# Staggering the normalisation and hi/lo split of the transposed activations across ScalarE and VectorE in the first value-projection loop

A Trainium2 kernel in Tile, reviewed for correctness before it was run.

## The reference

~~~python
import math
import jax, jax.numpy as jnp
from jax import lax
import numpy as np
D_MODEL = 2048
BATCH = 1
SEQ = 512
DEPTH = 1
D_MIX = D_MODEL
ATTN_WIDTH = D_MIX // 2
CONV_WIDTH = D_MIX - ATTN_WIDTH
HEAD_DIM = 128
N_ATTN_HEADS = ATTN_WIDTH // HEAD_DIM
CONV_KERNEL = 31
Q_BLOCK = 128
RMS_EPS = 1e-6
LN_EPS = 1e-5
IN_SPLITS = [ATTN_WIDTH, 2 * ATTN_WIDTH, 3 * ATTN_WIDTH, 4 * ATTN_WIDTH,
             4 * ATTN_WIDTH + CONV_WIDTH, 4 * ATTN_WIDTH + 2 * CONV_WIDTH]
D_IN = 4 * ATTN_WIDTH + 3 * CONV_WIDTH
kernel_name = "hybrid_stickbreak_conformer_layer"
def _rmsnorm(x, g):
    xf = x.astype(jnp.float32)
    y = xf * lax.rsqrt(jnp.mean(xf * xf, axis=-1, keepdims=True) + RMS_EPS)
    return (y * g.astype(jnp.float32)).astype(x.dtype)
def _layernorm(x, g, b):
    xf = x.astype(jnp.float32)
    mu = jnp.mean(xf, axis=-1, keepdims=True)
    var = jnp.mean(jnp.square(xf - mu), axis=-1, keepdims=True)
    y = (xf - mu) * lax.rsqrt(var + LN_EPS)
    return (y * g.astype(jnp.float32) + b.astype(jnp.float32)).astype(x.dtype)
def _stick_breaking_attention(q, k, v):
    B, S, H, D = q.shape
    n_blk = S // Q_BLOCK
    scale = 1.0 / math.sqrt(D)
    kh = k.transpose(0, 2, 1, 3)
    vh = v.transpose(0, 2, 1, 3)
    qb = q.reshape(B, n_blk, Q_BLOCK, H, D).transpose(1, 0, 3, 2, 4)
    starts = jnp.arange(n_blk, dtype=jnp.int32) * Q_BLOCK
    key_pos = jnp.arange(S, dtype=jnp.int32)
    def one_block(args):
        qblk, t0 = args
        z = jnp.einsum('bhqd,bhkd->bhqk', qblk, kh,
                       preferred_element_type=jnp.float32) * scale
        q_pos = t0 + jnp.arange(Q_BLOCK, dtype=jnp.int32)
        causal = key_pos[None, :] < q_pos[:, None]
        log_1m_beta = jnp.where(causal, -jax.nn.softplus(z), 0.0)
        suffix = lax.cumsum(log_1m_beta, axis=3, reverse=True) - log_1m_beta
        log_a = jax.nn.log_sigmoid(z) + suffix
        a = jnp.where(causal, jnp.exp(log_a), 0.0).astype(vh.dtype)
        o = jnp.einsum('bhqk,bhkd->bhqd', a, vh, preferred_element_type=jnp.float32)
        return o.astype(vh.dtype)
    out = lax.map(one_block, (qb, starts))
    return out.transpose(1, 0, 3, 2, 4).reshape(B, S, H * D)
def _conformer_conv(u, g_glu, conv_w, conv_b, ln_g, ln_b, w_pw2, b_pw2):
    h = u * jax.nn.sigmoid(g_glu)
    C = h.shape[-1]
    h = lax.conv_general_dilated(
        h, conv_w.astype(h.dtype), window_strides=(1,),
        padding=[(CONV_KERNEL - 1, 0)],
        dimension_numbers=('NWC', 'WIO', 'NWC'),
        feature_group_count=C) + conv_b
    h = _layernorm(h, ln_g, ln_b)
    h = jax.nn.silu(h)
    return h @ w_pw2 + b_pw2
def setup_inputs(seed: int = 0) -> dict:
    key = jax.random.key(seed)
    ks = jax.random.split(key, 11)
    x = jax.random.normal(ks[0], (BATCH, SEQ, D_MODEL), jnp.float32)
    g_pre = 1.0 + 0.02 * jax.random.normal(ks[1], (D_MODEL,), jnp.float32)
    w_in = jax.random.normal(ks[2], (D_MODEL, D_IN), jnp.float32) * D_MODEL ** -0.5
    conv_w = jax.random.normal(ks[3], (CONV_KERNEL, 1, CONV_WIDTH), jnp.float32) * CONV_KERNEL ** -0.5
    conv_b = 0.02 * jax.random.normal(ks[4], (CONV_WIDTH,), jnp.float32)
    ln_g = 1.0 + 0.02 * jax.random.normal(ks[5], (CONV_WIDTH,), jnp.float32)
    ln_b = 0.02 * jax.random.normal(ks[6], (CONV_WIDTH,), jnp.float32)
    w_pw2 = jax.random.normal(ks[7], (CONV_WIDTH, CONV_WIDTH), jnp.float32) * CONV_WIDTH ** -0.5
    b_pw2 = 0.02 * jax.random.normal(ks[8], (CONV_WIDTH,), jnp.float32)
    w_out = jax.random.normal(ks[9], (D_MIX, D_MODEL), jnp.float32) * D_MIX ** -0.5
    g_post = 1.0 + 0.02 * jax.random.normal(ks[10], (D_MODEL,), jnp.float32)
    return {"x": x, "g_pre": g_pre, "w_in": w_in, "conv_w": conv_w, "conv_b": conv_b,
            "ln_g": ln_g, "ln_b": ln_b, "w_pw2": w_pw2, "b_pw2": b_pw2,
            "w_out": w_out, "g_post": g_post}
def reference(x, g_pre, w_in, conv_w, conv_b, ln_g, ln_b, w_pw2, b_pw2, w_out, g_post):
    B, S, _ = x.shape
    for _layer in range(DEPTH):
        h = _rmsnorm(x, g_pre)
        proj = h @ w_in
        q, k, v, z_att, u, g_glu, z_conv = jnp.split(proj, IN_SPLITS, axis=-1)
        q = q.reshape(B, S, N_ATTN_HEADS, HEAD_DIM)
        k = k.reshape(B, S, N_ATTN_HEADS, HEAD_DIM)
        v = v.reshape(B, S, N_ATTN_HEADS, HEAD_DIM)
        y_att = _stick_breaking_attention(q, k, v) * jax.nn.silu(z_att)
        y_conv = _conformer_conv(u, g_glu, conv_w, conv_b, ln_g, ln_b,
                                 w_pw2, b_pw2) * jax.nn.silu(z_conv)
        y = jnp.concatenate([y_att, y_conv], axis=-1) @ w_out
        x = x + _rmsnorm(y, g_post)
    return x
_drawn_inputs = setup_inputs
def setup_inputs(seed=0):
    import zlib
    import numpy as np
    out = dict(_drawn_inputs(seed))
    spreads = {}
    factors = {'conv_b': 2.804, 'ln_g': 4.752, 'ln_b': 5.604, 'b_pw2': 3.722, 'g_post': 4.055}
    for name, (base, spread) in spreads.items():
        noise = np.random.default_rng([zlib.crc32(name.encode()), seed]).standard_normal(out[name].shape)
        drawn = base * np.exp(spread * noise) if base else spread * noise
        out[name] = __import__('jax').numpy.asarray(drawn.astype(out[name].dtype))
    for name, factor in factors.items():
        out[name] = (out[name] * factor).astype(out[name].dtype)
    return out
~~~

## The kernel before

This version passed the check below.

~~~python
import math
from collections import deque
from contextlib import ExitStack, nullcontext
from functools import partial
import concourse.bass as bass
import concourse.tile as tile
from concourse import mybir
from concourse._compat import with_exitstack
from concourse.masks import make_identity
F32 = mybir.dt.float32
F32R = mybir.dt.float32r
AF = mybir.ActivationFunctionType
ALU = mybir.AluOpType
P = 128
S = 512
D = 2048
KT = D // P
NT = S // P
WID = 1024
CT = WID // P
NH = 8
TAPS = 31
RMS_EPS = 1e-6
LN_EPS = 1e-5
QK_SCALE = 1.0 / math.sqrt(128.0)
LN_EXP = "natural_log_exp_and_others"
C_Q, C_K, C_V, C_ZA, C_U, C_G, C_ZC = (i * WID for i in range(7))
Z_OFF = {3: 0, 2: 512, 0: 896, 1: 1024}
A_OFF = {0: 0, 1: 512, 3: 896, 2: 1024}
ZW = 1280
SOFTMAX_TICKS, SPLIT_TICKS = 4, 2
LATER = 300
SUMS_FROM = 8
@with_exitstack
def hybrid_layer(
    ctx: ExitStack,
    tc: tile.TileContext,
    x: bass.AP,
    g_pre: bass.AP,
    w_in: bass.AP,
    conv_w: bass.AP,
    conv_b: bass.AP,
    ln_g: bass.AP,
    ln_b: bass.AP,
    w_pw2: bass.AP,
    b_pw2: bass.AP,
    w_out: bass.AP,
    g_post: bass.AP,
    out: bass.AP,
):
    nc = tc.nc
    xf = x.flatten_outer_dims()
    of = out.flatten_outer_dims()
    const = ctx.enter_context(tc.tile_pool(name="const", bufs=1))
    act8 = ctx.enter_context(tc.tile_pool(name="act8", bufs=8))
    raws = ctx.enter_context(tc.tile_pool(name="raws", bufs=2))
    his = ctx.enter_context(tc.tile_pool(name="his", bufs=2))
    los = ctx.enter_context(tc.tile_pool(name="los", bufs=2))
    t2p = ctx.enter_context(tc.tile_pool(name="t2p", bufs=32))
    small = ctx.enter_context(tc.tile_pool(name="small", bufs=4))
    dram = ctx.enter_context(tc.tile_pool(name="dram", bufs=1, space=bass.MemoryType.DRAM))
    mmp = ctx.enter_context(tc.tile_pool(name="mmp", bufs=4, space=bass.MemoryType.PSUM))
    start = ExitStack()
    trp = start.enter_context(tc.tile_pool(name="trp", bufs=4, space=bass.MemoryType.PSUM))
    early = start.enter_context(tc.tile_pool(name="early", bufs=1))
    att = ExitStack()
    def t2(name, dt=F32):
        return t2p.tile([P, S], dt, tag="t2", name=name)
    def late(name, dt=F32):
        return late_pool.tile([P, S], dt, tag="late", name=name)
    def mm(name):
        return mmp.tile([P, S], F32, tag="mm", name=name)
    def f32(ap):
        return ap.bitcast(F32)
    def split(hi, lo, src, scale=None):
        if scale is None:
            nc.scalar.activation(hi, src, AF.Copy)
            nc.vector.tensor_tensor(out=lo, in0=src, in1=f32(hi), op=ALU.subtract)
        else:
            nc.scalar.activation(hi, src, AF.Copy, scale=scale)
            nc.vector.scalar_tensor_tensor(
                out=lo, in0=src, scalar=scale, in1=f32(hi), op0=ALU.mult, op1=ALU.subtract
            )
    def rsqrt_table(y, v):
        nc.scalar.activation(y, v, AF.Ln)
        nc.scalar.activation(y, y, AF.Exp, scale=-0.5)
    def rsqrt_step(y, v, t):
        if v.shape[1] == 1:
            nc.vector.scalar_tensor_tensor(
                out=t, in0=y, scalar=v, in1=y, op0=ALU.mult, op1=ALU.mult
            )
        else:
            nc.vector.tensor_tensor(out=t, in0=y, in1=y, op=ALU.mult)
            nc.vector.tensor_tensor(out=t, in0=t, in1=v, op=ALU.mult)
        nc.vector.tensor_scalar(out=t, in0=t, scalar1=-0.5, scalar2=1.5, op0=ALU.mult, op1=ALU.add)
        nc.vector.tensor_tensor(out=y, in0=y, in1=t, op=ALU.mult)
    def rsqrt(y, v, t):
        rsqrt_table(y, v)
        rsqrt_step(y, v, t)
    nc.scalar.preload_act_table_set(LN_EXP)
    ident = const.tile([P, P], F32, name="ident")
    make_identity(nc, ident)
    mean_f = const.tile([P, 1], F32, name="mean_f")
    nc.gpsimd.memset(mean_f, 1.0 / WID)
    mean_w = const.tile([P, P], F32R, name="mean_w")
    nc.gpsimd.tensor_copy(mean_w, mean_f.to_broadcast([P, P]))
    xts = [[t2(f"x{m}_{j}") for j in range(4)] for m in range(NT)]
    def load_x(m, j):
        nc.sync.dma_start(xts[m][j], xf[m * P : (m + 1) * P, j * S : (j + 1) * S])
    h_hi = [act8.tile([P, 4, S], F32R, tag="act", name=f"h_hi{j}") for j in range(4)]
    h_lo = [act8.tile([P, 4, S], F32R, tag="act", name=f"h_lo{j}") for j in range(4)]
    g_rows = early.tile([KT, P], F32, name="g_rows")
    g_col = const.tile([P, KT], F32, name="g_col")
    def turn_g():
        ps = trp.tile([P, S], F32, tag="tr", name="g_ps")
        nc.tensor.transpose(ps[:, :KT], g_rows, ident[:KT, :KT])
        nc.vector.tensor_copy(g_col, ps[:, :KT])
    NV = TAPS + 4
    V_CB, V_LG, V_LB, V_PB = TAPS, TAPS + 1, TAPS + 2, TAPS + 3
    vec = const.tile([P, CT, NV], F32, name="vec")
    rows = early.tile([NV, WID], F32, name="rows")
    def load_vectors():
        nc.sync.dma_start(rows[0:TAPS, :], conv_w.rearrange("k o c -> (k o) c"))
        for i, src in ((V_CB, conv_b), (V_LG, ln_g), (V_LB, ln_b), (V_PB, b_pw2)):
            nc.sync.dma_start(rows[i : i + 1, :], src[None, :])
    def turn_vectors():
        ps = trp.tile([P, S], F32, tag="tr", name="vec_ps")
        for c in range(CT):
            nc.tensor.transpose(
                ps[:, c * NV : (c + 1) * NV], rows[:, c * P : (c + 1) * P], ident[:NV, :NV],
            )
        nc.vector.tensor_copy(
            vec, ps[:, : CT * NV].rearrange("p (c v) -> p c v", v=NV)
        )
    sums = [small.tile([P, 4], F32, tag="ss", name=f"ss{m}") for m in range(NT)]
    def square(m, j, eng=None):
        junk = t2(f"junk{m}_{j}")
        total = sums[m][:, j : j + 1]
        if eng is None:
            nc.scalar.activation(junk, xts[m][j], AF.Square, accum_out=total)
        else:
            eng.tensor_tensor_reduce(
                out=junk, in0=xts[m][j], in1=xts[m][j], scale=1.0, scalar=0.0,
                op0=ALU.mult, op1=ALU.add, accum_out=total,
            )
    roots = {}
    def root_table(m):
        v = small.tile([P, 1], F32, tag="v", name=f"v{m}")
        y = small.tile([P, 1], F32, tag="y", name=f"y{m}")
        nc.vector.reduce_sum(out=v, in_=sums[m], axis=mybir.AxisListType.X)
        nc.vector.tensor_scalar(
            out=v, in0=v, scalar1=1.0 / D, scalar2=RMS_EPS, op0=ALU.mult, op1=ALU.add
        )
        rsqrt_table(y, v)
        roots[m] = y, v
    def root(m):
        y, v = roots[m]
        rsqrt_step(y, v, small.tile([P, 1], F32, tag="t", name=f"t{m}"))
        return y
    whole = {}
    def turn_x(m, j):
        ps = trp.tile([P, S], F32, tag="tr", name=f"xT{m}_{j}")
        for i in range(4):
            cs = slice(i * P, (i + 1) * P)
            nc.tensor.transpose(ps[:, cs], xts[m][j][:, cs], ident)
        if m == 0:
            whole[j] = early.tile([P, 4, S], F32, tag="whole", bufs=3, name=f"xw{j}")
        src = ps.rearrange("p (i t) -> p i t", i=4)
        ms = slice(m * P, (m + 1) * P)
        hi, lo = h_hi[j][:, :, ms], h_lo[j][:, :, ms]
        nc.scalar.activation(hi, src, AF.Copy)
        nc.scalar.copy(whole[j][:, :, ms], src)
        nc.vector.tensor_tensor(out=lo, in0=src, in1=f32(hi), op=ALU.subtract)
    rbc = []
    def broadcast_roots():
        ps = trp.tile([P, S], F32, tag="tr", name="r_ps")
        for m in range(NT):
            wide = t2(f"rw{m}")[:, :P]
            nc.vector.tensor_copy(wide, roots[m][0].to_broadcast([P, P]))
            nc.tensor.transpose(ps[:, m * P : (m + 1) * P], wide, ident)
        rbc.append(t2("rbc"))
        nc.scalar.copy(rbc[0], ps)
    def norm(k):
        x = whole[k // 4][:, k % 4, :]
        nc.vector.scalar_tensor_tensor(
            out=x, in0=x, scalar=g_col[:, k : k + 1], in1=rbc[0], op0=ALU.mult, op1=ALU.mult
        )
        split(h_hi[k // 4][:, k % 4, :], h_lo[k // 4][:, k % 4, :], x)
    floor = [0]
    def stream(src, kn, name, ahead=2000):
        ahead = min(ahead, tc.cur_priority - floor[0])
        with tc.high_priority(offset=ahead) if ahead > 0 else nullcontext():
            raw, hi, lo = fetch(src, kn, name)
            split(hi, lo, raw)
        return hi, lo
    def fetch(src, kn, name):
        n = src.shape[1]
        raw = raws.tile([P, kn, n], F32, tag="raw", name=f"r_{name}")
        hi = his.tile([P, kn, n], F32R, tag="hi", name=f"h_{name}")
        lo = los.tile([P, kn, n], F32R, tag="lo", name=f"l_{name}")
        nc.sync.dma_start(raw, src.rearrange("(k p) c -> p k c", p=P))
        return raw, hi, lo
    steps = []
    latest = [None]
    class Step:
        def __init__(self, load, units):
            self.load, self.units = load, units
    def mm3(ps, w, a, first, last):
        (wh, wl), (ah, al) = w, a
        nc.tensor.matmul(ps, wh, ah, start=first, stop=False)
        nc.tensor.matmul(ps, wh, al, start=False, stop=False)
        latest[0] = nc.tensor.matmul(ps, wl, ah, start=False, stop=last).ins
    def h_at(k, lo=0, hi=S):
        return h_hi[k // 4][:, k % 4, lo:hi], h_lo[k // 4][:, k % 4, lo:hi]
    def pair(c0, post, name):
        ps = {}
        def unit(half, i):
            def go(w):
                hi, lo = w
                if half == 0:
                    ps[i] = mm(f"{name}_{i}")
                cs = slice(i * P, (i + 1) * P)
                for k in range(8):
                    mm3(
                        ps[i], (hi[:, k, cs], lo[:, k, cs]), h_at(half * 8 + k),
                        half == 0 and k == 0, half == 1 and k == 7,
                    )
                if half == 1:
                    post(i, ps[i])
            return go
        for half in range(2):
            src = w_in[half * 1024 : (half + 1) * 1024, c0 : c0 + 256]
            steps.append(Step(
                lambda src=src, half=half: stream(src, 8, f"{name}{half}"),
                [unit(half, 0), unit(half, 1)],
            ))
    bgq = deque()
    sig, conv = {}, {}
    def post_g(c):
        def post(i, ps):
            sig[c + i] = t2(f"sig{c + i}")
            nc.scalar.activation(sig[c + i], ps, AF.Sigmoid)
        return post
    def post_u(c):
        def post(i, ps):
            ct = c + i
            hg = hgp.tile([P, TAPS - 1 + S], F32, tag="hg", name=f"hg{ct}")
            nc.gpsimd.memset(hg[:, : TAPS - 1], 0.0)
            nc.vector.tensor_tensor(out=hg[:, TAPS - 1 :], in0=ps, in1=sig.pop(ct), op=ALU.mult)
            acc = t2(f"acc{ct}")
            conv[ct] = acc
            bgq.append(lambda: nc.vector.tensor_scalar(
                out=acc, in0=hg[:, 0:S], scalar1=vec[:, ct, 0:1],
                scalar2=vec[:, ct, V_CB : V_CB + 1], op0=ALU.mult, op1=ALU.add,
            ))
            for j in range(1, TAPS):
                bgq.append(lambda j=j: nc.vector.scalar_tensor_tensor(
                    out=acc, in0=hg[:, j : j + S], scalar=vec[:, ct, j : j + 1], in1=acc,
                    op0=ALU.mult, op1=ALU.add,
                ))
            bgq.append(lambda: add_to_sum(ct))
        return post
    s_hi, s_lo = {}, {}
    ln_sums = {}
    def add_to_sum(c):
        if c == 1:
            ln_sums[0] = t2("ln_sum")
            nc.gpsimd.tensor_tensor(out=ln_sums[0], in0=conv[0], in1=conv[1], op=ALU.add)
        elif c > 1:
            nc.gpsimd.tensor_tensor(out=ln_sums[0], in0=ln_sums[0], in1=conv[c], op=ALU.add)
    def mean_of(src, name):
        hi, lo = late(f"{name}_hi", F32R), late(f"{name}_lo", F32R)
        split(hi, lo, src)
        ps = op2.tile([P, S], F32, tag="o2", name=f"ln_{name}")
        nc.tensor.matmul(ps, mean_w, hi, start=True, stop=False)
        nc.tensor.matmul(ps, mean_w, lo, start=False, stop=True)
        return ps
    def layer_norm():
        mu = mean_of(ln_sums[0], "mu")
        yield
        sqs = [late(f"ln_sq{c}") for c in range(CT)]
        for c in range(CT):
            nc.vector.tensor_tensor(out=conv[c], in0=conv[c], in1=mu, op=ALU.subtract)
            nc.scalar.activation(sqs[c], conv[c], AF.Square)
            if c >= 2:
                eng = nc.gpsimd if c % 2 == 0 else nc.vector
                eng.tensor_tensor(out=sqs[c % 2], in0=sqs[c % 2], in1=sqs[c], op=ALU.add)
            yield
        nc.vector.tensor_tensor(out=sqs[0], in0=sqs[0], in1=sqs[1], op=ALU.add)
        var = mean_of(sqs[0], "var")
        v, y, t = late("ln_v"), late("ln_y"), late("ln_t")
        nc.vector.tensor_scalar_add(v, var, LN_EPS)
        tc.keep_in_program_order(nc.scalar.preload_act_table_set(LN_EXP))
        rsqrt(y, v, t)
        yield
        for c in range(CT):
            nc.vector.tensor_tensor(out=conv[c], in0=conv[c], in1=y, op=ALU.mult)
            nc.scalar.activation(
                conv[c], conv[c], AF.Silu, scale=vec[:, c, V_LG : V_LG + 1],
                bias=vec[:, c, V_LB : V_LB + 1],
            )
            yield
        for c in range(CT):
            s_hi[c], s_lo[c] = late(f"s_hi{c}", F32R), t2(f"s_lo{c}", F32R)
            split(s_hi[c], s_lo[c], conv[c])
            yield
    v_hi, v_lo, q_parts, k_parts, o_raw = {}, {}, {}, {}, {}
    heads_ready, ticks = deque(), [0]
    def v_src(chunk, kg):
        return w_in[kg * S : (kg + 1) * S, C_V + chunk * S : C_V + (chunk + 1) * S]
    def v_load(chunk, kg):
        return stream(v_src(chunk, kg), 4, f"v{chunk}{kg}")
    def v_block(chunk, kg, m, ps, w):
        hi, lo = w
        for i in range(4):
            k = kg * 4 + i
            ah, al = h_at(k, m * P, (m + 1) * P)
            first, last = k == 0, k == KT - 1
            nc.tensor.matmul(ps, ah, hi[:, i, :], start=first, stop=False)
            nc.tensor.matmul(ps, ah, lo[:, i, :], start=False, stop=False)
            nc.tensor.matmul(ps, al, hi[:, i, :], start=False, stop=last)
        if kg == 3:
            a, b = t2(f"v_hi{chunk}_{m}", F32R), t2(f"v_lo{chunk}_{m}", F32R)
            v_hi[chunk, m], v_lo[chunk, m] = a, b
            split(a, b, ps, scale=roots[m][0] if chunk == 0 else None)
    def values(chunk):
        ps = {}
        def unit(kg, ms):
            def go(w):
                for m in ms:
                    if kg == 0:
                        ps[m] = mm(f"v{chunk}_{m}")
                    v_block(chunk, kg, m, ps[m], w)
            return go
        for kg in range(4):
            steps.append(Step(
                lambda kg=kg: v_load(chunk, kg), [unit(kg, (0, 1)), unit(kg, (2, 3))]
            ))
    def post_q(h):
        def post(i, ps):
            a, b = t2(f"q_hi{h + i}", F32R), t2(f"q_lo{h + i}", F32R)
            q_parts[h + i] = a, b
            split(a, b, ps, scale=QK_SCALE)
        return post
    def post_k(h):
        def post(i, ps):
            a, b = t2(f"k_hi{h + i}", F32R), t2(f"k_lo{h + i}", F32R)
            k_parts[h + i] = a, b
            split(a, b, ps)
            heads_ready.append((h + i, ticks[0] + 2))
        return post
    def keep_past(t):
        for b in range(NT):
            o = Z_OFF[b] + b * P
            blk = t[:, o : o + P]
            nc.gpsimd.affine_select(
                out=blk, in_=blk, compare_op=ALU.is_gt, fill=0.0, base=0,
                pattern=[[-1, P]], channel_multiplier=1,
            )
    def attend(h):
        (qh, ql), (kh, kl) = q_parts.pop(h), k_parts.pop(h)
        chunk, hs = h // 4, slice((h % 4) * P, (h % 4 + 1) * P)
        z = zp.tile([P, 3 * S], F32, tag="z", name=f"z{h}")
        for b in (3, 2, 0, 1):
            w = (b + 1) * P
            ts = slice(b * P, (b + 1) * P)
            mm3(z[:, Z_OFF[b] : Z_OFF[b] + w], (qh[:, ts], ql[:, ts]), (kh[:, :w], kl[:, :w]),
                True, True)
        t1 = attp.tile([P, ZW], F32, tag="t1", name=f"t1_{h}")
        t3 = attp.tile([P, ZW], F32, tag="t3", name=f"t3_{h}")
        zz = z[:, :ZW]
        tc.keep_in_program_order(nc.scalar.preload_act_table_set(LN_EXP))
        nc.scalar.activation(t1, zz, AF.Abs)
        nc.scalar.activation(t1, t1, AF.Exp, scale=-1.0)
        nc.scalar.activation(t1, t1, AF.Ln, bias=1.0)
        nc.vector.scalar_tensor_tensor(
            out=t1, in0=zz, scalar=0.0, in1=t1, op0=ALU.max, op1=ALU.add
        )
        keep_past(t1)
        for b in range(NT):
            sl = slice(Z_OFF[b], Z_OFF[b] + (b + 1) * P)
            src = t1[:, sl][:, ::-1]
            nc.vector.tensor_tensor_scan(
                out=t3[:, sl][:, ::-1], data0=src, data1=src, initial=0.0,
                op0=ALU.add, op1=ALU.bypass,
            )
        nc.vector.tensor_tensor(out=t3, in0=zz, in1=t3, op=ALU.subtract)
        nc.scalar.activation(t3, t3, AF.Exp)
        keep_past(t3)
        yield
        aps = zp.tile([P, 3 * S], F32, tag="z", name=f"aT{h}")
        for sb in range(NT):
            for b in range(sb, NT):
                o = A_OFF[sb] + (b - sb) * P
                i = Z_OFF[b] + sb * P
                nc.tensor.transpose(aps[:, o : o + P], t3[:, i : i + P], ident)
        ah = attp.tile([P, ZW], F32R, tag="ah", name=f"ah{h}")
        al = attp.tile([P, ZW], F32R, tag="al", name=f"al{h}")
        split(ah, al, aps[:, :ZW])
        yield
        o_ps = op.tile([P, S], F32, tag="o", name=f"o_ps{h}")
        for sb in range(NT):
            w = (NT - sb) * P
            asl = slice(A_OFF[sb], A_OFF[sb] + w)
            mm3(o_ps[:, sb * P :], (v_hi[chunk, sb][:, hs], v_lo[chunk, sb][:, hs]),
                (ah[:, asl], al[:, asl]), sb == 0, sb == NT - 1)
        o_raw[h] = t2(f"o{h}")
        nc.scalar.copy(o_raw[h], o_ps)
        yield
    def attention():
        while True:
            while not heads_ready or ticks[0] < heads_ready[0][1]:
                yield
            h = heads_ready.popleft()[0]
            stages = attend(h)
            for wait in (SOFTMAX_TICKS, SPLIT_TICKS, 0):
                next(stages)
                for _ in range(wait):
                    yield
    def post_za(h):
        def post(i, ps):
            sz = t2(f"sz{h + i}")
            nc.scalar.activation(sz, ps, AF.Silu)
            o = o_raw[h + i]
            nc.gpsimd.tensor_tensor(out=o, in0=o, in1=sz, op=ALU.mult)
        return post
    szc = {}
    def post_zc(c):
        def post(i, ps):
            szc[c + i] = t2(f"szc{c + i}")
            nc.scalar.activation(szc[c + i], ps, AF.Silu)
        return post
    def pointwise(t):
        def unit(i):
            def go(w):
                hi, lo = w
                c = 2 * t + i
                ps = mm(f"pw{c}")
                cs = slice(i * P, (i + 1) * P)
                for k in range(CT):
                    mm3(ps, (hi[:, k, cs], lo[:, k, cs]), (s_hi[k], s_lo[k]), k == 0, k == CT - 1)
                yc = szc[c]
                nc.vector.scalar_tensor_tensor(
                    out=yc, in0=ps, scalar=vec[:, c, V_PB : V_PB + 1], in1=yc,
                    op0=ALU.add, op1=ALU.mult,
                )
            return go
        src = w_pw2[:, t * 256 : (t + 1) * 256]
        steps.append(Step(lambda: stream(src, 8, f"pw{t}"), [unit(0), unit(1)]))
    HT = S // 2
    form = {}
    partial_form = []
    def y_raw(k, half):
        t = o_raw[k] if k < CT else szc[k - CT]
        return t[:, half * HT : (half + 1) * HT]
    def make_form(q):
        hi = act8.tile([P, CT, HT], F32R, tag="act", name=f"f_hi{q}")
        lo = act8.tile([P, CT, HT], F32R, tag="act", name=f"f_lo{q}")
        form[q] = hi, lo
        tt = nc.vector.tensor_tensor
        plain = {1: (0, 0), 2: (CT, 0), 4: (CT, 1)}
        if q in plain:
            k0, half = plain[q]
            for k in range(CT):
                split(hi[:, k], lo[:, k], y_raw(k0 + k, half))
            return
        if q in (5, 7):
            partial_form[:] = [
                t2(f"form{q}_{j}").rearrange("p (i t) -> p i t", i=2) for j in range(4)
            ]
        for k in range(CT):
            f = partial_form[k // 2][:, k % 2]
            if q == 5:
                tt(out=f, in0=y_raw(k, 1), in1=y_raw(CT + k, 1), op=ALU.subtract)
            elif q == 6:
                tt(out=f, in0=f, in1=y_raw(k, 0), op=ALU.subtract)
            elif q == 3:
                tt(out=f, in0=f, in1=y_raw(CT + k, 0), op=ALU.add)
            else:
                tt(out=f, in0=y_raw(k, 0), in1=y_raw(k, 1), op=ALU.subtract)
            if k % 2:
                j = k // 2
                split(hi[:, k - 1 : k + 1], lo[:, k - 1 : k + 1], partial_form[j])
    yg, xr, gp = {}, {}, {}
    ssy = const.tile([P, NT, 4], F32, name="ssy")
    def load_final():
        for e in range(4):
            gp[e] = fin.tile([P, S], F32, tag="gp", bufs=4, name=f"gp{e}")
            nc.sync.dma_start(gp[e], g_post[e * S : (e + 1) * S].partition_broadcast(P))
    def load_residual(m):
        xr[m] = act8.tile([P, 4, S], F32, tag="act", name=f"xr{m}")
        nc.sync.dma_start(xr[m], xf[m * P : (m + 1) * P, :].rearrange("t (e c) -> t e c", e=4))
    SUMS = ((5, (0, 0), (0, 1)), (6, 5, (1, 1)), (4, 6, (1, 0)), (7, (0, 1), (1, 1)))
    PLAIN = {1: (0, 0), 3: (1, 1), 2: (1, 0)}
    ORDER = (1, 5, 6, 3, 2, 7, 4)
    w_sum = {}
    sumq = deque()
    def w_block(r, c, p, kg):
        rows = slice((r * 2 + kg) * S, (r * 2 + kg + 1) * S)
        cols = slice((2 * p + c) * S, (2 * p + c + 1) * S)
        return w_out[rows, cols].rearrange("(k p) c -> p k c", p=P)
    def plan_sums():
        for q, base, more in SUMS:
            for accumulate in (False, True):
                for p in range(2):
                    for kg in range(2):
                        def go(q=q, base=base, more=more, accumulate=accumulate, p=p, kg=kg):
                            if accumulate:
                                return nc.gpsimd.dma_start(
                                    w_sum[q, p, kg], w_block(*more, p, kg), accum_op=ALU.add
                                )
                            w_sum[q, p, kg] = dram.tile([P, 4, S], F32, name=f"ws{q}{p}{kg}")
                            return nc.gpsimd.dma_start(
                                w_sum[q, p, kg],
                                w_sum[base, p, kg] if isinstance(base, int)
                                else w_block(*base, p, kg),
                            )
                        sumq.append(go)
    plan_sums()
    turn = [0]
    def parts(name):
        turn[0] += 1
        if turn[0] % 3 == 0:
            return (
                fin.tile([P, 4, S], F32R, tag="hi", bufs=1, name=f"h_{name}"),
                fin.tile([P, 4, S], F32R, tag="lo", bufs=1, name=f"l_{name}"),
            )
        return (
            his.tile([P, 4, S], F32R, tag="hi", name=f"h_{name}"),
            los.tile([P, 4, S], F32R, tag="lo", name=f"l_{name}"),
        )
    def load_w(q, p, kg):
        name = f"w{q}{p}{kg}"
        n = ORDER.index(q)
        if (p, kg) == (1, 0) and n + 1 < len(ORDER):
            make_form(ORDER[n + 1])
        ahead = min(2000, tc.cur_priority - floor[0])
        with tc.high_priority(offset=ahead):
            raw = raws.tile([P, 4, S], F32, tag="raw", name=f"r_{name}")
            nc.sync.dma_start(raw, w_block(*PLAIN[q], p, kg) if q in PLAIN else w_sum[q, p, kg])
            hi, lo = parts(name)
            split(hi, lo, raw)
        return hi, lo
    banks = {}
    def keep(tag, m, e, name):
        yg[m, e] = t2(f"{name}{m}_{e}")
        return yg[m, e]
    def square_sum(m, e, src):
        junk = fin.tile([P, S], F32, tag="junk", bufs=1, name=f"jy{m}_{e}")
        nc.scalar.activation(junk, src, AF.Square, accum_out=ssy[:, m, e : e + 1])
    def product_done(q, p, i):
        m1, m2 = i, 2 + i
        a, b = banks.get(("a", p, i)), banks.get(("b", p, i))
        tt = nc.vector.tensor_tensor
        if q == 1:
            nc.scalar.copy(keep("s1", m1, 2 * p, "s1_"), a)
        elif q == 5:
            nc.scalar.copy(keep("t5", m2, 2 * p + 1, "t5_"), b)
        elif q == 6:
            nc.scalar.copy(keep("r", m1, 2 * p + 1, "r_"), a)
        elif q == 3:
            c12 = yg[m1, 2 * p + 1]
            tt(out=c12, in0=b, in1=c12, op=ALU.subtract)
            done(m1, 2 * p + 1)
        elif q == 2:
            c11 = yg[m1, 2 * p]
            tt(out=c11, in0=banks["c", p, i], in1=c11, op=ALU.add)
            done(m1, 2 * p)
        elif q == 7:
            c22 = yg[m2, 2 * p + 1]
            tt(out=c22, in0=c22, in1=a, op=ALU.subtract)
            done(m2, 2 * p + 1)
        else:
            e = 2 * p
            c21 = keep("c21", m2, e, "c21_")
            square_sum(m2, e, a)
            scaled = partial(nc.vector.tensor_tensor, out=c21, in0=a, in1=gp[e], op=ALU.mult)
            if p == 0:
                scaled()
                sum_most(m2)
                finish(m1, 2, lambda: None)
            else:
                with tc.manual_schedule(engines={mybir.EngineType.DVE}):
                    finish(m2, 2, scaled)
            return
        if q == 2 and p == 1:
            sum_most(m1)
    def done(m, e):
        square_sum(m, e, yg[m, e])
        nc.vector.tensor_tensor(out=yg[m, e], in0=yg[m, e], in1=gp[e], op=ALU.mult)
    def bank(q, p, i):
        which = {1: "a", 6: "a", 7: "a", 4: "a", 5: "b", 3: "b", 2: "c"}[q]
        if q in (1, 2, 5):
            pool, tag = (mmp, "mm") if q == 1 else (op2, "o2")
            banks[which, p, i] = pool.tile([P, S], F32, tag=tag, name=f"{which}{p}{i}")
        return banks[which, p, i]
    def product(q):
        first, last = q in (1, 2, 5), q in (4, 2, 3)
        def run(w, p, kg, i):
            if kg == 0:
                bank(q, p, i)
            ps = bank_of(q, p, i)
            hi, lo = w
            fh, fl = form[q]
            for k in range(4):
                kk = kg * 4 + k
                ts = slice(i * P, (i + 1) * P)
                st, en = first and kk == 0, kk == CT - 1
                nc.tensor.matmul(ps, fh[:, kk, ts], hi[:, k, :], start=st, stop=False, skip_group_check=True)
                nc.tensor.matmul(ps, fh[:, kk, ts], lo[:, k, :], start=False, stop=False, skip_group_check=True)
                nc.tensor.matmul(ps, fl[:, kk, ts], hi[:, k, :], start=False, stop=en, skip_group_check=True)
            if kg == 1:
                product_done(q, p, i)
            elif q == ORDER[0] and (p, i) == (0, 0):
                tc.keep_in_program_order(nc.scalar.preload_act_table_set(LN_EXP))
        def bank_of(q, p, i):
            which = {1: "a", 6: "a", 7: "a", 4: "a", 5: "b", 3: "b", 2: "c"}[q]
            return banks[which, p, i]
        held = []
        for p in range(2):
            for kg in range(2):
                if q == 4 and p == 1:
                    if kg == 0:
                        units = [lambda w: held.append(w)]
                    else:
                        def half(i):
                            def go(w):
                                run(held[0], 1, 0, i)
                                run(w, 1, 1, i)
                            return go
                        units = [half(0), half(1)]
                else:
                    units = [
                        lambda w, p=p, kg=kg, i=i: run(w, p, kg, i) for i in range(2)
                    ]
                if q == 4 and (p, kg) in ((0, 0), (0, 1)):
                    rest = units[1]
                    units[1] = lambda w, rest=rest, kg=kg: (rest(w), load_residual(2 * kg), load_residual(2 * kg + 1))
                steps.append(Step(lambda q=q, p=p, kg=kg: load_w(q, p, kg), units))
    most = {}
    def sum_most(m):
        v = const.tile([P, 1], F32, name=f"fv{m}")
        nc.vector.tensor_tensor(out=v, in0=ssy[:, m, 0:1], in1=ssy[:, m, 1:2], op=ALU.add)
        nc.vector.tensor_tensor(out=v, in0=v, in1=ssy[:, m, 3:4], op=ALU.add)
        nc.vector.tensor_scalar(
            out=v, in0=v, scalar1=1.0 / D, scalar2=RMS_EPS, op0=ALU.mult, op1=ALU.add
        )
        most[m] = v
    def finish(m, left, scaled):
        v = most[m]
        y = small.tile([P, 1], F32, tag="y", name=f"fy{m}")
        t = small.tile([P, 1], F32, tag="t", name=f"ft{m}")
        nc.vector.scalar_tensor_tensor(
            out=v, in0=ssy[:, m, left : left + 1], scalar=1.0 / D, in1=v, op0=ALU.mult, op1=ALU.add
        )
        scaled()
        rsqrt(y, v, t)
        for e in range(4):
            o = xr[m][:, e, :]
            if e == 1 or e == 3 and m < 3:
                nc.scalar.mul(yg[m, e], yg[m, e], y)
                nc.gpsimd.tensor_tensor(out=o, in0=yg[m, e], in1=o, op=ALU.add)
            else:
                nc.vector.scalar_tensor_tensor(
                    out=o, in0=yg[m, e], scalar=y, in1=o, op0=ALU.mult, op1=ALU.add
                )
            nc.sync.dma_start(of[m * P : (m + 1) * P, e * S : (e + 1) * S], o)
    def heads(t):
        pair(C_Q + t * 256, post_q(2 * t), f"q{t}")
        pair(C_K + t * 256, post_k(2 * t), f"k{t}")
    def gates_a(t):
        pair(C_ZA + t * 256, post_za(2 * t), f"za{t}")
    def gates_c(t):
        pair(C_ZC + t * 256, post_zc(2 * t), f"zc{t}")
    def conv_in(t):
        pair(C_G + t * 256, post_g(2 * t), f"g{t}")
        pair(C_U + t * 256, post_u(2 * t), f"u{t}")
    conv_in(0)
    heads(0)
    conv_in(1)
    heads(1)
    values(1)
    conv_in(2)
    heads(2)
    conv_in(3)
    heads(3)
    gates_a(0)
    gates_a(1)
    gates_c(0)
    gates_a(2)
    n_norm = len(steps)
    gates_c(1)
    gates_c(2)
    gates_c(3)
    gates_a(3)
    n_in = len(steps)
    for t in range(4):
        pointwise(t)
    n_pw = len(steps)
    for q in ORDER:
        product(q)
    ctx.enter_context(tc.manual_schedule(engines={mybir.EngineType.PE}))
    ps0 = [mm(f"v0_{m}") for m in range(NT)]
    with tc.manual_schedule(engines={mybir.EngineType.DVE, mybir.EngineType.Activation}):
        w0 = {}
        def load_w0(kg, eng=nc.sync):
            raw, hi, lo = (
                raws.tile([P, 4, S], F32, tag="raw", name=f"r_v0{kg}"),
                his.tile([P, 4, S], F32R, tag="hi", name=f"h_v0{kg}"),
                los.tile([P, 4, S], F32R, tag="lo", name=f"l_v0{kg}"),
            )
            w0[kg] = raw, hi, lo
            if kg == 0:
                for i in range(4):
                    eng.dma_start(raw[:, i], v_src(0, 0)[i * P : (i + 1) * P, :])
            else:
                eng.dma_start(raw, v_src(0, kg).rearrange("(k p) c -> p k c", p=P))
        def part(kg, i):
            raw, hi, lo = w0[kg]
            k = kg * 4 + i
            split(hi[:, i], lo[:, i], raw[:, i], g_col[:, k : k + 1])
        nc.sync.dma_start(g_rows, g_pre.rearrange("(k p) -> k p", p=P))
        load_x(0, 0)
        load_w0(0, nc.scalar)
        for m in range(1, NT):
            load_x(m, 0)
        for m in range(NT):
            load_x(m, 1)
        load_w0(1)
        for m in range(NT):
            load_x(m, 2)
        for m in range(NT):
            load_x(m, 3)
        floor[0] = tc.cur_priority
        turn_g()
        blocks = [(kg, m) for kg in range(4) for m in range(NT)]
        squares = {}
        for n, (j, m) in enumerate((j, m) for j in range(4) for m in range(NT)):
            squares.setdefault(n * 3 // 8, []).append((m, j, nc.vector if n % 2 else None))
        def turn_block(n):
            if n < len(blocks):
                kg, m = blocks[n]
                turn_x(m, kg)
        turn_block(0)
        for i in range(4):
            part(0, i)
        turn_block(1)
        normed = 0
        for n, (kg, m) in enumerate(blocks):
            if n == 6 + 2:
                broadcast_roots()
            turn_block(n + 2)
            v_block(0, kg, m, ps0[m], w0[kg][1:])
            if kg < 3:
                if m == 0 and kg > 0:
                    load_w0(kg + 1)
                for i in ((0,), (1, 2), (3,), ())[m]:
                    part(kg + 1, i)
            for sq in squares.get(n, ()):
                square(*sq)
            if n == 6:
                for other in range(NT):
                    root_table(other)
                for other in range(NT):
                    root(other)
            for _ in range((0, 0, 0, 0, 0, 0, 0, 0, 2, 2, 1, 1, 1, 2, 2, 2)[n]):
                norm(normed)
                normed += 1
        while normed < KT:
            norm(normed)
            normed += 1
    load_vectors()
    turn_vectors()
    start.close()
    zp = att.enter_context(tc.tile_pool(name="zp", bufs=1, space=bass.MemoryType.PSUM))
    op = att.enter_context(tc.tile_pool(name="op", bufs=1, space=bass.MemoryType.PSUM))
    attp = att.enter_context(tc.tile_pool(name="attp", bufs=1))
    hgp = att.enter_context(tc.tile_pool(name="hgp", bufs=2))
    heads_run = attention()
    def background(count, later):
        for _ in range(count):
            if bgq:
                tc.cur_priority += later
                bgq.popleft()()
                tc.cur_priority -= later
    loaded = {0: steps[0].load()}
    for n, step in enumerate(steps):
        if n == n_norm:
            att.close()
            op2 = ctx.enter_context(
                tc.tile_pool(name="op2", bufs=4, space=bass.MemoryType.PSUM)
            )
            late_stack = ExitStack()
            late_pool = late_stack.enter_context(tc.tile_pool(name="late", bufs=11))
            ln = layer_norm()
            bgq.extend([lambda: next(ln, None)] * (3 * CT + 3))
        if n == n_pw - 1:
            make_form(ORDER[0])
        if n == n_pw:
            late_stack.close()
            fin = ctx.enter_context(tc.tile_pool(name="fin", bufs=1))
            load_final()
        if n >= SUMS_FROM and sumq:
            tc.add_manual_dep(
                sumq.popleft()().ins, latest[0].name,
                mybir.DependencyInfo(mybir.DependencyClass.Sync, mybir.DependencyReason.DATA),
                reason="not before its step",
            )
        if n + 1 < len(steps):
            loaded[n + 1] = steps[n + 1].load()
        w = loaded.pop(n)
        for unit in step.units:
            unit(w)
            if n < n_norm:
                ticks[0] += 1
                next(heads_run)
                background(4, LATER)
            else:
                background(2, 0)
_INS = ["x", "g_pre", "w_in", "conv_w", "conv_b", "ln_g", "ln_b", "w_pw2", "b_pw2", "w_out", "g_post"]
_OUTS = [((1, 512, 2048), "float32")]
def kernel(**inputs):
    import numpy as _np
    import concourse.bacc as _bacc
    import concourse.tile as _tile
    from concourse import mybir as _mybir
    from concourse.bass_utils import run_bass_kernel_spmd as _run
    nc = _bacc.Bacc("TRN2", target_bir_lowering=False, num_devices=1)
    arrays, args = {}, []
    for name in _INS:
        a = _np.ascontiguousarray(inputs[name])
        arrays[f"in_{name}_dram"] = a
        args.append(nc.dram_tensor(f"in_{name}_dram", a.shape, _mybir.dt.from_np(a.dtype), kind="ExternalInput").ap())
    for i, (shape, dtype) in enumerate(_OUTS):
        dt = _mybir.dt.from_np(_np.dtype(dtype))
        args.append(nc.dram_tensor(f"out_{i}_dram", shape, dt, kind="ExternalOutput").ap())
    with _tile.TileContext(nc) as tc:
        hybrid_layer(tc, *args)
    r = _run(nc, [arrays], core_ids=[0])
    got = tuple(r.results[0][f"out_{i}_dram"] for i in range(len(_OUTS)))
    return got[0]
~~~

## The change

Each `norm(k)` used to run a VectorE multiply, a ScalarE copy to the high part and a VectorE subtract for the low part back to back, so under the fixed engine order VectorE waited for ScalarE every time. `norm` now issues the multiply and the copy and returns the subtract as a closure, which `norm_next` runs after the next multiply has been issued. The per-block counts are rearranged so that the one-step lag still finishes the first group before its buffer is reused. The remaining norms and the last subtract are drained after the loop.

~~~diff
--- before.py
+++ after.py
@@ -184,9 +184,11 @@
         x = whole[k // 4][:, k % 4, :]
         nc.vector.scalar_tensor_tensor(
             out=x, in0=x, scalar=g_col[:, k : k + 1], in1=rbc[0], op0=ALU.mult, op1=ALU.mult
         )
-        split(h_hi[k // 4][:, k % 4, :], h_lo[k // 4][:, k % 4, :], x)
+        hi, lo = h_hi[k // 4][:, k % 4, :], h_lo[k // 4][:, k % 4, :]
+        nc.scalar.activation(hi, x, AF.Copy)
+        return lambda: nc.vector.tensor_tensor(out=lo, in0=x, in1=f32(hi), op=ALU.subtract)
     floor = [0]
     def stream(src, kn, name, ahead=2000):
         ahead = min(ahead, tc.cur_priority - floor[0])
         with tc.high_priority(offset=ahead) if ahead > 0 else nullcontext():
@@ -744,9 +746,13 @@
         turn_block(0)
         for i in range(4):
             part(0, i)
         turn_block(1)
-        normed = 0
+        normed = []
+        def norm_next():
+            normed.append(norm(len(normed)))
+            if len(normed) > 1:
+                normed[-2]()
         for n, (kg, m) in enumerate(blocks):
             if n == 6 + 2:
                 broadcast_roots()
             turn_block(n + 2)
@@ -762,14 +768,13 @@
                 for other in range(NT):
                     root_table(other)
                 for other in range(NT):
                     root(other)
-            for _ in range((0, 0, 0, 0, 0, 0, 0, 0, 2, 2, 1, 1, 1, 2, 2, 2)[n]):
-                norm(normed)
-                normed += 1
-        while normed < KT:
-            norm(normed)
-            normed += 1
+            for _ in range((0, 0, 0, 0, 0, 0, 0, 0, 2, 3, 0, 1, 2, 1, 1, 2)[n]):
+                norm_next()
+        while len(normed) < KT:
+            norm_next()
+        normed[-1]()
     load_vectors()
     turn_vectors()
     start.close()
     zp = att.enter_context(tc.tile_pool(name="zp", bufs=1, space=bass.MemoryType.PSUM))
~~~

## The check

The check is the build for the chip, then a run in the instruction-level simulator with its race detector on. The run must end, and the outputs must be finite and agree with the reference within bounds. The ways it can end:

A. it passes
B. a data race: two accesses to the same memory (SBUF, PSUM or DRAM) that nothing orders, a PSUM bank conflict among them
C. a semaphore race: a wait that different increments can meet, or an increment or clear that is not ordered with a wait and can change what the wait sees
D. deadlock or hang: instructions wait on each other for ever, whether the build finds the cycle, the simulator stops, or the run times out
E. NaN or inf turns up in an output or on the way
F. wrong values: finite, but they differ from the reference by more than the check allows
G. a read of memory that was never written or still holds another tile's data, or an access out of bounds
H. the build refuses the kernel: no space, an operand or instruction that the hardware rules do not allow, or a check of the builder such as low-precision accumulation
I. the chip stops the program with an error

## The review, before the run

The change touches only `norm`, `normed` and the new `norm_next`, the count tuple and the drain after the loop. The loop runs under `manual_schedule` for DVE and Activation, and PE is in program order too. A bad order would therefore show up as a cycle or as wrong data.

**Closure accounting.** `normed.append(norm(len(normed)))` evaluates the length before appending, so k runs 0, 1, 2 and so on. Closure k runs at `normed[-2]()` when norm k+1 has been issued. The drain stops at 16 entries and `normed[-1]()` runs closure 15. Each closure runs exactly once. `x`, `hi` and `lo` are locals of each `norm` call, so nothing is late-bound to another k.

**Counts.** The tuple has 16 entries and gives 2, 3, 0, 1, 2, 1, 1, 2 for n = 8 to 15, which is 12 norms. The `while` loop does the remaining four.

**Slots of `whole` (least trusted place).** The tag has `bufs=3` for four tiles, so `whole[3]` needs the slot of `whole[0]`.
- Its first write is `nc.scalar.copy(whole[j]...)` in `turn_x(0, 3)`. That is block 12, reached by `turn_block(n + 2)` at n = 10.
- The last reader of `whole[0]` is now the deferred subtract of norm 3, issued with norm 4.
- Norms 0 and 1 fall at n = 8, and norms 2, 3 and 4 at n = 9. Closure 3 is therefore on VectorE before n = 10 begins.
- With the old count of two at n = 9 and nothing else changed, closure 3 would have come after the ScalarE write that waits for it, which is a cycle. The 3 avoids this.

**Norm 4 moved up to n = 9.** It reads `whole[1]`, filled by blocks 4 to 7, which are turned by n = 5. It overwrites `h_hi[1]`, whose raw values `v_block` reads at n = 4 to 7. Both precede it in program order, so Tile's write-after-read wait points backwards.

**Later groups.**
- Norm 8 is at n = 13. Its group is read by `v_block` at n = 8 to 11 and filled by blocks turned at n = 6 to 9.
- Norms 9 to 11 fall at n = 14 and 15.
- Norms 12 to 15 run in the drain, after `v_block` at n = 15. No raw value is overwritten before its matmul.

**Mixed hi/lo state.** Between the ScalarE copy and the deferred subtract, `h_hi` is normalised and `h_lo` is still raw for one k. No matmul of that group is issued in the gap. The next `h_at` readers are the units in `steps`, after `normed[-1]()`.

**In-order waits.** The VectorE order is multiply k, then subtract k-1, and the subtract waits for ScalarE copy k-1, already issued. ScalarE copy k waits for multiply k, issued just before it. No wait points forward.

**Other reads.**
- `rbc[0]` is written in `broadcast_roots` at n = 8, before the first norm. The closure does not use it.
- The multiply of k+1 writes a different row of `whole`, so the delayed read of `x` is intact.

**Pool close.** `start.close()` frees `early` and `trp` after closure 15, so the later pools that reuse the space wait for every reader.

**Resources.** There are no new tiles, PSUM banks, DMAs or explicit semaphores. The `t2`, `raw`, `hi` and `lo` allocation order is unchanged. The instruction total is the same, so `tc.cur_priority` after the block and the `stream` offsets are as before.

**Numerics.** The arithmetic is the same: fp32 multiply, a copy rounded into F32R, and an fp32 subtract. The operands are the same shapes, all starting at partition 0.

What remains is the scheduler interleaving the early high-priority `stream` splits differently with the reordered block. They are gated by the unchanged `raw`, `hi` and `lo` slots.

Chances: A 94%, B 1%, C 0.5%, D 2%, E 0.3%, F 1%, G 0.7%, H 0.4%, I 0.1%.

Forecast: A

## The result

The version passed the check.

## An earlier try

An earlier version of this change deadlocked:

~~~text
DeadlockException: Deadlock detected!
Tile xw3_529 (needed by I-531, InstTensorCopy from kernel.py::172) is waiting for a slot of tag 'whole' of pool 'early' (bufs=3); all of that tag's slots are held by xw0_174, xw1_257, xw2_370.
Tile r_u00_776 (needed by I-779, InstDMACopy from kernel.py::203) is waiting for a slot of tag 'raw' of pool 'raws' (bufs=2); all of that tag's slots are held by r_g01_720, r_v03_483.
Tile h_g01_721 (needed by I-724, InstActivation from kernel.py::77) is waiting for a slot of tag 'hi' of pool 'his' (bufs=2); all of that tag's slots are held by h_g00_715, h_v03_484.
If the tiles on a line above must be live at the same time, raise bufs= for their tag or give some of them another tag.
  line 842, in kernel: with _tile.TileContext(nc) as tc:
~~~

From that version to this one:

~~~diff
--- before.py
+++ after.py
@@ -769,7 +769,7 @@
                     root_table(other)
                 for other in range(NT):
                     root(other)
-            for _ in range((0, 0, 0, 0, 0, 0, 0, 0, 2, 2, 1, 1, 1, 2, 2, 2)[n]):
+            for _ in range((0, 0, 0, 0, 0, 0, 0, 0, 2, 3, 0, 1, 2, 1, 1, 2)[n]):
                 norm_next()
         while len(normed) < KT:
             norm_next()
~~~

## Why

**The slot of `whole`.** The tag has `bufs=3` and four tiles are made, one for each j in `turn_x`. `whole[3]` therefore needs the slot of `whole[0]`. Its first write is `nc.scalar.copy(whole[j][:, :, ms], src)` in `turn_x(0, 3)`. That is block 12, and `turn_block(n + 2)` reaches it at n = 10. The last reader of `whole[0]` is the deferred subtract of norm 3, which `normed[-2]()` issues only once norm 4 has been issued.

With the passing tuple, n = 8 issues norms 0 and 1, and n = 9 issues norms 2, 3 and 4. Subtract 3 is on VectorE before n = 10 begins, so the ScalarE write waits for something earlier in code order.

**The earlier try decides this.** It differs only in the count tuple, with 2 at n = 9 and 1 at n = 10. Norm 4, and with it subtract 3, then fell at the end of n = 10, after `turn_x(0, 3)`. The holder `whole[0]` is older, but its last read came later in code order than the waiting write. The message names exactly this: `xw3_529` waits while the slots are held by `xw0_174, xw1_257, xw2_370`.

A later read on another engine is not yet a cycle. VectorE must also be stuck behind ScalarE, and the code supplies that:
- At n = 10, kg = 2 and m = 2, so `part(kg + 1, i)` is `part(3, 3)`. Its ScalarE copy is queued behind the blocked write. Its VectorE operation reads that copy's `hi` and stands ahead of subtract 3.
- The subtract inside `turn_x(0, 3)` reads the same PSUM bank as the blocked copy. If two reads of one bank are also serialised, VectorE already stops there.

The message does not say which edge stops VectorE first. It is consistent with `part(3, 3)` not having run, since `r_v03_483` still holds a `raw` slot. The `r_u00` and `h_g01` lines are followers: both tiles come after the loop in code order and wait for slots that older, stalled work holds.

**Moving norm 4 forward.** It now runs at n = 9 and overwrites `h_hi[1]`. The raw values there are read by `v_block` at n = 4 to 7, and `whole[1]` is filled by n = 5. Norm 8 is at n = 13, after its group's matmuls at n = 8 to 11. Norms 12 to 15 run after the loop. Within one n the norms come after `v_block`, so a count that issued norm 8 by n = 10 would have put the overwrite before the raw read at n = 11 in program order and given wrong values (not run).

**The closures.** `x`, `hi` and `lo` are locals of each `norm` call, so each lambda keeps its own k. `normed[-2]()` runs closures 0 to 14 and `normed[-1]()` runs closure 15. Without that last call, `h_lo` for k = 15 would stay unnormalised (not run).

**The mixed state.** Between copy k and subtract k, `h_hi` is normalised while `h_lo` is raw. No matmul reads that k in the gap, because the next readers are the units in `steps`, after the drain.

**Not settled.** No run separates the 3 at n = 9 from the other tuple entries that moved with it. By the code, the 3 is the one that matters. No timing is shown, so whether the lag saves time is open.

## On a chip

The pass shows values and ordering in the simulator, and nothing shown gives a time on a chip, so whether the lag really hides ScalarE's copy behind VectorE's next multiply is open. ScalarE and VectorE also both read the `ps` bank in `turn_x`; the Trainium skill's page "PSUM — Partial Sum Buffer" says that two engines reading one bank and quadrant at once raise an error on the chip, and this change leaves those reads as they were.

## The review in hindsight

The forecast was right. The deciding step was to treat the deferred subtract as the new last reader of `whole[0]` and to count it against `turn_x(0, 3)`: "Closure 3 is therefore on VectorE before n = 10 begins." The earlier try confirms the place and agrees with the count, though other tuple entries moved with it.

One step was thin. The review says that with two at n = 9 "closure 3 would have come after the ScalarE write that waits for it, which is a cycle." Later in code on another engine does not by itself make a cycle, because VectorE could have run on to subtract 3 and freed the slot. What closes it is work ahead of subtract 3 on VectorE that needs ScalarE past the blocked copy, such as `part(3, 3)` at n = 10. The "In-order waits" paragraph looked only at the multiply, copy and subtract of the norms and left out these neighbours.

## What to carry to other kernels

When a read is delayed by one step, find every buffer for which it becomes the last reader, and place it in code order against the first write of the tile that takes that slot. With engines held to program order, follow each queue between the two points: a blocked write on one engine becomes a deadlock when the other engine's queue needs that engine before it reaches the freeing read. Re-count the schedule around the lag, since here a change to the count tuple alone separated a deadlock from a pass.
